# A change to a kernel

A Trainium2 kernel in Tile for eight cores. Each change is traced through the code before it is run; then its result is given, and at the end why.

## The inputs

From the reference program:

~~~python
D_MODEL = 1024
BATCH = 1
SEQ = 256
DEPTH = 2
HEAD_DIM = 64
D_MIX = D_MODEL
D_CONV = D_MIX // 4
D_RWKV = D_MIX // 4
D_NSA = D_MIX - D_CONV - D_RWKV
CONV_WIDTH = 31
CONV_GROUPS = D_CONV // HEAD_DIM
CONV_EPS = 1e-5
RWKV_HEADS = D_RWKV // HEAD_DIM
LORA_W = 64
LORA_A = 64
LORA_G = 128
RWKV_GN_EPS = 64e-5
NSA_HEADS = D_NSA // HEAD_DIM
NSA_KV_HEADS = 2
NSA_GROUP = NSA_HEADS // NSA_KV_HEADS
CMP_BLOCK = 32
CMP_STRIDE = 16
CMP_HIDDEN = 2 * HEAD_DIM
SEL_BLOCK = 64
N_SEL = 16
WINDOW = 512
Q_BLOCK = 128
FORCE_SCORE = 1e4
NEG_INF = -1e30
PEER_HEADS = 8
PEER_KEYS = 128
PEER_TOPK = 16
PEER_QDIM = 256
N_EXPERTS = PEER_KEYS * PEER_KEYS
PEER_CHUNK = 128
RMS_EPS = 1e-6
N_CONV_IN = 2 * D_CONV
N_RWKV_IN = 3 * D_RWKV + LORA_W + LORA_A + LORA_G
N_Q_IN = D_NSA
N_KV_IN = 6 * NSA_KV_HEADS * HEAD_DIM
N_GATE_IN = 3 * NSA_HEADS
N_IN = N_CONV_IN + N_RWKV_IN + N_Q_IN + N_KV_IN + N_GATE_IN
kernel_name = 'hymba_conv_rwkv7_nsa_peer_adaln'
~~~

The reference program's inputs, by name, type and shape, before any split over the cores:

~~~text
x: bfloat16 [1, 256, 1024]
c: bfloat16 [1, 1024]
ada_w: bfloat16 [2, 1024, 6144]
ada_b: bfloat16 [2, 6144]
norm1_g: bfloat16 [2, 1024]
norm2_g: bfloat16 [2, 1024]
w_in: bfloat16 [2, 1024, 2840]
conv_dw_w: bfloat16 [2, 31, 1, 256]
conv_dw_b: bfloat16 [2, 256]
conv_gn_g: bfloat16 [2, 256]
conv_gn_b: bfloat16 [2, 256]
rwkv_mu: bfloat16 [2, 1024]
rwkv_w0: bfloat16 [2, 256]
rwkv_w_up: bfloat16 [2, 64, 256]
rwkv_a0: bfloat16 [2, 256]
rwkv_a_up: bfloat16 [2, 64, 256]
rwkv_g_up: bfloat16 [2, 128, 256]
rwkv_k_k: bfloat16 [2, 256]
rwkv_k_a: bfloat16 [2, 256]
rwkv_r_k: bfloat16 [2, 4, 64]
rwkv_ln_g: bfloat16 [2, 256]
rwkv_ln_b: bfloat16 [2, 256]
nsa_ck_pos: bfloat16 [2, 32, 64]
nsa_ck_w1: bfloat16 [2, 2048, 128]
nsa_ck_w2: bfloat16 [2, 128, 64]
nsa_cv_pos: bfloat16 [2, 32, 64]
nsa_cv_w1: bfloat16 [2, 2048, 128]
nsa_cv_w2: bfloat16 [2, 128, 64]
w_out: bfloat16 [2, 1024, 1024]
peer_wq: bfloat16 [2, 1024, 2048]
peer_k1: bfloat16 [2, 128, 128]
peer_k2: bfloat16 [2, 128, 128]
peer_u: bfloat16 [2, 16384, 1024]
peer_v: bfloat16 [2, 16384, 1024]
final_g: bfloat16 [1024]
~~~

## The kernel

This version passes the check below. Parts that the changes do not touch are left out, as marked.

~~~python
import math
import ml_dtypes
import numpy as np
import concourse.bass as bass
from concourse import mybir
F = mybir.ActivationFunctionType
OP = mybir.AluOpType
AX = mybir.AxisListType
BF = mybir.dt.bfloat16
# ... lines 10 to 16 stand in the diff
L = 2
GROUPS = [list(range(8))]
NEG = -1e30
def input_shard_spec():
    return {
        "x": (None, EIGHT, None),
# ... lines 23 to 41 left out
    }
def _consts():
    i = np.arange(128)[:, None]
    j = np.arange(128)[None, :]
    same = (i // 64) == (j // 64)
    cols = {}
# ... lines 48 to 58 stand in the diff
        cols["cmp%d" % q] = np.where((16 * n + 31 <= i + 128 * q) & (n < 15), 0.0, NEG)
    cols["ident2"] = (i % 64) == np.arange(64)[None, :]
    cols["valid"] = np.where(i >= 31, 1.0, 0.0)
    cols["odd"] = np.zeros((128, 1))
    off, arrs, o = {}, [], 0
    for k, v in cols.items():
        v = np.asarray(v, dtype=np.float32)
        off[k] = (o, o + v.shape[1])
        o += v.shape[1]
        arrs.append(v)
    return off, np.ascontiguousarray(np.concatenate(arrs, axis=1).astype(ml_dtypes.bfloat16))
def kernel(tc, ins, outs):
    nc = tc.nc
    V, S, P, PE, SP = nc.vector, nc.scalar, nc.gpsimd, nc.tensor, nc.sync
# ... lines 73 to 83 stand in the diff
        tc.tile_pool(name="act", bufs=1) as act,
        tc.tile_pool(name="tmp", bufs=2) as tmp,
        tc.tile_pool(name="psum", bufs=4, space=bass.MemoryType.PSUM) as psum,
    ):
        def ps(shape, dt=F32, name="ps"):
            return psum.tile(shape, dt, tag="ps", name=name)
        def pq(shape, dt=F32, name="pq"):
            return psum.tile(shape, dt, tag="pq", bufs=2, name=name)
        def pc_(shape, dt=F32, name="pt"):
            return psum.tile(shape, dt, tag="pt", bufs=2, name=name)
# ... lines 94 to 100 left out
        gate_dma = [None, 0]
# ... lines 102 to 117 left out
        SP.dma_start(out=xr[:], in_=ins["x"][0])
        crow = cst.tile([8, 128], BF, name="crow")
        SP.dma_start(out=crow[:], in_=ins["c"][0].rearrange("(a b) -> a b", b=128))
        row = lambda nm: ins[nm].rearrange("l (a b) -> (l a) b", b=128)
        r128 = cst.tile([44, 128], BF, name="r128")
        NC = carr.shape[1]
        cb = cst.tile([128, NC], BF, name="cb")
        SP.dma_start(out=cb[:], in_=table[:, :])
        def C(name, rows=slice(0, 128)):
            a, b = off[name]
            return cb[rows, a:b]
        ident = C("ident")
        ident16 = cst.tile([128, 128], HF, name="ident16")
# ... lines 131 to 138 left out
        SP.dma_start(out=r128[0:16, :], in_=row("norm1_g"))
        SP.dma_start(out=r128[32:44, :], in_=row("ada_b"))
        SP.dma_start(out=r128[16:32, :], in_=row("norm2_g"))
# ... lines 142 to 168 left out
        def load_win(l):
            w = {}
            wi = ins["w_in"][l].rearrange("(a p) n -> p a n", p=128)
            wc = wts.tile([128, 8, 1027], BF, name="wc")
            def col(dst, n, start):
                pre(wc[:, :, dst : dst + n], wi[:, :, bass.ds(start, n)])
            pre(wc[:, :, 128:256], wi[:, :, 1280:1408])
            if l == 0:
                small_a()
            col(64, 64, hd64 + 768)
            up = wts.tile([128, 3, 64], BF, name="up")
            P.memset(up[:], 0.0)
            pre(up[0:64, 0, :], ins["rwkv_w_up"][l])
# ... lines 182 to 205 stand in the diff
            prow = wts.tile([32, 2, 64], BF, name="prow")
            for k, nm in enumerate(("ck", "cv")):
                pre(prow[:, k, :], ins["nsa_%s_pos" % nm][l])
                pre(w2[:, k, :], ins["nsa_%s_w2" % nm][l])
            for k, nm in enumerate(("ck", "cv")):
                vv = ins["nsa_%s_w1" % nm][l].rearrange("(a p) n -> p a n", p=128)
                for q in range(2):
                    pre(w1[:, k, 8 * q : 8 * q + 8, :], vv[:, 8 * q : 8 * q + 8, :])
            w.update(w1=w1, w2=w2, prow=prow)
        def load_wo(l, w):
            wo = wts.tile([128, 8, 1024], BF, tag="wo", name="wo")
# ... lines 217 to 222 left out
        def load_q(l, w):
# ... lines 224 to 227 left out
            kk = wts.tile([128, 2, 128], BF, name="kk")
            pre(kk[:, 0, :], ins["peer_k1"][l])
            pre(kk[:, 1, :], ins["peer_k2"][l])
            w.update(wq=wq, kk=kk)
        def last_pe():
            return last_on(mybir.EngineType.PE)
        def last_on(engine):
            return next(i for i in reversed(nc.cur_bb.bb.instructions) if i.engine == engine)
# ... lines 236 to 256 stand in the diff
            for q in range(4):
                pre(un[:, q, :], uv[:, 4 * j4 + q, :])
            w.setdefault("un", []).append(un)
        def load_v(l, w):
            vt = wts.tile([128, 16, 1024], BF, tag="vt", name="vt")
# ... lines 262 to 266 left out
        V.tensor_copy(iota8[:], C("iota").unsqueeze(2).to_broadcast([128, 128, 8]))
# ... lines 268 to 270 left out
        V.tensor_copy(onesf[:], C("same"))
        meanf = cst.tile([128, 128], F32, name="meanf")
        V.tensor_scalar(out=meanf[:], in0=onesf[:], scalar1=1.0 / 64.0, scalar2=None, op0=OP.mult)
# ... lines 274 to 282 left out
        one = eps[:, 4:5]
# ... lines 284 to 288 left out
        SP.dma_start(out=par[:, 0:1], in_=parrow[bass.ds(pid, 1), :].rearrange("a (p o) -> (a p) o", o=1))
        V.tensor_scalar(out=par[:, 1:2], in0=par[:, 0:1], scalar1=-1.0, scalar2=1.0, op0=OP.mult, op1=OP.add)
# ... lines 291 to 296 left out
        pt = ps([128, 8], BF)
# ... lines 298 to 304 left out
        pt = ps([128, 256], BF)
        for d in range(8):
            PE.transpose(pt[:, 32 * d : 32 * d + 32], xr[:, 128 * d : 128 * d + 128], ident[0:32, 0:32])
        xT = act.tile([128, 8, 32], F32, tag="xT", bufs=2, name="xT")
        V.tensor_copy(xT[:].rearrange("p a b -> p (a b)"), pt[:])
        c128 = cst.tile([128, 44], F32, name="c128")
        def c128_make():
            pt = pq([128, 44], BF)
            PE.transpose(pt[:], r128[:], ident[0:44, 0:44])
            V.tensor_copy(c128[:], pt[:])
        cx = {}
        def ca_make():
            tc.keep_in_program_order(V.tensor_copy(ra[0:14, 64:128], ra[0:14, 0:64]))
            pt = pq([128, 36], BF)
            tc.keep_in_program_order(PE.transpose(pt[:], ra[:], ident[0:36, 0:36]))
            ca = cst.tile([128, 36], F32, name="ca")
            V.tensor_copy(ca[:], pt[:])
            om = cst.tile([128, 36], F32, name="om")
# ... lines 323 to 326 left out
        def cb_make():
            tc.keep_in_program_order(V.tensor_copy(rb[0:12, 64:128], rb[0:12, 0:64]))
            pt = pq([128, 96], BF)
# ... lines 330 to 339 left out
        mods = []
        nxw = []
        def mod_mm(l, pin=False):
            pm = pq([128, 6])
            for n in range(6):
                for k in range(8):
                    it = PE.matmul(pm[:, n : n + 1], lhsT=ada[l][:, k, 128 * n : 128 * n + 128], rhs=cs[:, k : k + 1],
# ... lines 347 to 378 left out
        def norm(xT, gs, sh, odt=HF):
# ... lines 380 to 397 left out
        def group_norm(xs, ei, pool):
# ... lines 399 to 404 left out
            rs = tmp.tile([128, 128], F32, tag="t128", bufs=8, name="grs")
            S.activation(rs[:], vv[:], F.Ln, bias=eps[:, ei : ei + 1])
            S.activation(rs[:], rs[:], F.Exp, scale=-0.5)
            return pxc, rs
        def layer(l, xT, w):
            mv, gs = mods[l]
            wc, up = w["wc"], w["up"]
            h = norm(xT, gs[:, 0:8], mv[:, 0:8])
            Hp = act.tile([128, 8, 288], HF, tag="H", bufs=1, name="H")
# ... lines 414 to 420 stand in the diff
            def proj(p, c0, n, lo, hi):
                for d in range(8):
                    it = PE.matmul(p, lhsT=wc[:, d, c0 : c0 + n], rhs=Hp[:, d, lo:hi], start=(d == 0), stop=(d == 7))
                    if d == 0:
                        first = it
                return first
            def rwkv():
                def mix(o, p, n, mu, om):
                    t = tmp.tile([128, n], F32, tag="t128" if n == 128 else "t256", bufs=8 if n == 128 else 3, name="mx")
                    S.activation(t[:], p[:, 0:n], F.Copy, scale=mu)
                    V.scalar_tensor_tensor(out=o, in0=p[:, 1 : n + 1], scalar=om, in1=t[:], op0=OP.mult, op1=OP.add)
                wa = act.tile([128, 256], F32, tag="sA", name="wa")
                p = ps([128, 257])
# ... lines 434 to 447 stand in the diff
                S.activation(sp[0:64, 1], wa[0:64, :], F.Exp, scale=-2.0)
                S.activation(sp[0:64, 1], sp[0:64, 1], F.Ln, bias=one[0:64])
                S.activation(sp[0:64, 1], sp[0:64, 1], F.Exp, scale=-1.0)
                V.tensor_copy(lo[64:128, :], wa[64:128, :])
                V.tensor_scalar(out=lo[0:64, :], in0=sp[0:64, 1], scalar1=2.0, scalar2=-1.0, op0=OP.mult, op1=OP.add)
                rkv_proj(0, 0)
                rkv_proj(2, 384)
                yield
                if l == 0:
                    cb_make()
                rT, kT, vT = rkv[:, 0, :], rkv[:, 1, :], rkv[:, 2, :]
# ... lines 459 to 496 left out
                AR = act.tile([128, 2, 128], BF, name="AR")
                BT = act.tile([128, 128], BF, name="BT")
                KT = act.tile([128, 128], BF, name="KT")
                BKV = act.tile([128, 3, 128], HF, name="BKV")
                ePv, eXv = ePx[:, :, 1:65], ePx[:, :, 0:64]
                eC = ePx[:, :, 64:65].to_broadcast([128, 2, 64])
                tb = T128("tb")
                tk = T128("tk")
                V.tensor_mul(tb[:], kk[:], aT[:])
                V.tensor_mul(tb[:], tb[:], eN[:])
                S.copy(BT[:], tb[:])
                V.scalar_tensor_tensor(out=c2(AR[:, 0]), in0=c2(kk[:]), scalar=-1.0, in1=eXv, op0=OP.mult, op1=OP.mult)
# ... lines 509 to 563 stand in the diff
                PE.transpose(pta[:], AR[:, 0, :], ident)
                V.tensor_copy(tm[:, 0].rearrange("p c k -> p (c k)"), pta[:])
                ptb = ps([128, 3, 128], HF)
                for k in range(3):
                    PE.transpose(ptb[:, k, :], BKV[:, k, :], ident16[:])
                S.copy(tm[:, 1:4].rearrange("p a c k -> p (a c k)"), ptb[:].rearrange("p a k -> p (a k)"))
                levels(4)
# ... lines 571 to 578 stand in the diff
                yield
                levels(16)
                yield
                bo = T128("bo")
                V.scalar_tensor_tensor(out=bo[:], in0=rT, scalar=v64(l, "r_k"), in1=ke[:], op0=OP.mult, op1=OP.mult)
# ... lines 584 to 591 stand in the diff
                PE.matmul(pb[:], lhsT=onesf[:], rhs=bo[:], start=True, stop=True)
                bonus = act.tile([128, 128], F32, name="bonus")
                V.tensor_mul(bonus[:], pb[:], vT)
                yield
                pG = [ps([128, 128]) for _ in range(3)]
                for ch in range(3):
                    c, s = ch // 2, half[ch % 2]
                    if ch:
                        PE.matmul(pG[ch][half[c], 0:64], lhsT=WU[s, c, 0:64], rhs=tm[s, 1, c, :], start=True, stop=True)
                    o = half[1 if ch else 0]
                    PE.matmul(pG[ch][o, 64:128], lhsT=tm[s, 1, c, :], rhs=WU[s, c, 64:128], start=True, stop=False)
                    PE.matmul(pG[ch][o, 64:128], lhsT=tm[s, 2, c, :], rhs=tm[s, 3, c, :], start=False, stop=True)
                GT = act.tile([128, 64], HF, name="GT")
                S1 = act.tile([128, 3, 64], HF, name="S1")
                P.memset(S1[:], 0.0)
                HH = act.tile([128, 2, 64], F32, name="HH")
                id2 = C("ident2")
                V.tensor_copy(S1[0:64, 0, :], pG[0][0:64, 64:128])
                V.scalar_tensor_tensor(out=GT[0:64, :], in0=id2[0:64], scalar=ePx[0:64, 1, 64:65], in1=pG[1][0:64, 0:64], op0=OP.mult, op1=OP.add)
                V.scalar_tensor_tensor(out=GT[64:128, :], in0=id2[64:128], scalar=ePx[64:128, 0, 64:65], in1=pG[2][64:128, 0:64], op0=OP.mult, op1=OP.add)
# ... lines 612 to 619 stand in the diff
                for k in range(2):
                    pS = ps([128, 64])
# ... lines 622 to 634 stand in the diff
                pxc, rs = group_norm(oR[:], 2, ps)
                yr = T128("yr")
                V.scalar_tensor_tensor(out=yr[:], in0=pxc[:], scalar=v64(l, "ln_g"), in1=rs[:], op0=OP.mult, op1=OP.mult)
                V.scalar_tensor_tensor(out=yr[:], in0=yr[:], scalar=v64(l, "ln_b"), in1=bonus[:], op0=OP.add, op1=OP.add)
                t2 = act.tile([128, 128], F32, name="yrg")
                V.scalar_tensor_tensor(out=t2[:], in0=yr[:], scalar=par[:, 1:2], in1=res["g"][:], op0=OP.mult, op1=OP.mult)
                res["yr"] = t2
            def rgate():
                xg = act.tile([128, 256], F32, tag="sB", name="xg")
                p = pq([128, 257])
                pin_after(proj(p[:], 256, 128, 31, 288), anchors[0])
                t = tmp.tile([128, 256], F32, tag="t256", bufs=3, name="mxg")
                S.activation(t[:], p[:, 0:256], F.Copy, scale=cx["ca"][:, 33 + 2 * l : 34 + 2 * l])
                V.scalar_tensor_tensor(out=xg[:], in0=p[:, 1:257], scalar=cx["om"][:, 33 + 2 * l : 34 + 2 * l], in1=t[:], op0=OP.mult, op1=OP.add)
# ... lines 649 to 660 left out
            def conv():
                dg = cx["dg%d" % l]
                pval = ps([128, 256])
                pin_after(proj(pval[:], 768, 128, 32, 288), anchors[1])
                cg = tmp.tile([64, 256], F32, tag="t256", bufs=3, name="cg")
                S.activation(cg[:], pval[64:128, :], F.Exp, scale=-1.0)
                S.activation(cg[:], cg[:], F.Ln, bias=one[0:64])
                S.activation(cg[:], cg[:], F.Exp, scale=-1.0)
                yield
                u2 = act.tile([128, 288], HF, name="u2")
                P.memset(u2[:], 0.0)
                V.tensor_mul(u2[0:64, 30:286], pval[0:64, :], cg[:])
                P.tensor_copy(u2[64:128, 29:285], u2[0:64, 30:286])
                yield
                pc = ps([128, 128])
                for c in range(2):
                    for m in range(16):
                        PE.matmul(pc[half[c], :], lhsT=dg[:, m, :], rhs=u2[:, 2 * m + 128 * c : 2 * m + 128 * c + 128], start=(m == 0), stop=(m == 15))
                yc = T128("yc")
                S.activation(yc[:], pc[:], F.Identity, bias=v64(l, "dw_b"))
                yield
                pxc, rs = group_norm(yc[:], 1, ps)
                yield
                yn = act.tile([128, 128], F32, name="yn")
                V.scalar_tensor_tensor(out=yn[:], in0=pxc[:], scalar=v64(l, "gn_g"), in1=rs[:], op0=OP.mult, op1=OP.mult)
                V.tensor_scalar(out=yn[:], in0=yn[:], scalar1=v64(l, "gn_b"), scalar2=None, op0=OP.add)
                yield
                ye = act.tile([128, 128], F32, name="ye")
                S.activation(ye[:], yn[:], F.Exp, scale=-1.0)
                S.activation(ye[:], ye[:], F.Ln, bias=one)
                S.activation(ye[:], ye[:], F.Exp, scale=-1.0)
                yield
                V.tensor_mul(ye[:], ye[:], yn[:])
                res["ye"] = ye
            mixT = act.tile([128, 256], HF, name="mixT")
            def nsa():
# ... lines 697 to 703 stand in the diff
                proj(pk[:], 512, 128, 32, 288)
                KK = act.tile([128, 256], HF, name="KK")
                S.copy(KK[:], pk[:])
                yield
                vk = act.tile([128, 2, 128], HF, name="vk")
                gt = act.tile([128, 2, 3], F32, name="gt")
                p = pq([128, 2, 131])
                for q in range(2):
                    for d in range(8):
                        PE.matmul(p[:, q, :], lhsT=H[:, d, 128 * q : 128 * q + 128], rhs=wc[:, d, 896:1027], start=(d == 0), stop=(d == 7))
                S.copy(vk[:], p[:, :, 0:128])
                S.activation(gt[:], p[:, :, 128:131], F.Exp, scale=-1.0)
                S.activation(gt[:], gt[:], F.Ln, bias=one)
# ... lines 717 to 722 stand in the diff
                for k in range(2):
                    pin_after(PE.transpose(ppos[:, k, :], w["prow"][:, k, :], ident[0:32, 0:32]), anchors[5])
                Z = act.tile([128, 2, 290], HF, name="Z")
                P.memset(Z[:, :, 254:290], 0.0)
                V.tensor_copy(Z[0:64, :, 256:288], ppos[:])
                V.tensor_copy(Z[64:128, :, 256:287], ppos[:, :, 1:32])
                pz2 = pc_([128, 256])
                pin_after(proj(pz2[:], 640, 128, 32, 288), anchors[5])
                for k in range(2):
                    r0 = 64 * k
                    S.copy(Z[0:64, k, 0:256], pz2[r0 : r0 + 64, :])
# ... lines 734 to 736 left out
                for k in range(2):
                    for m in range(16):
                        it = PE.matmul(ph[:, k, :], lhsT=w["w1"][:, k, m, :], rhs=Z[:, k, 2 * m : 2 * m + 257 : 16], start=(m == 0), stop=(m == 15))
# ... lines 740 to 746 left out
                he = tmp.tile([128, 2, 15], F32, name="he")
                S.activation(he[:], hh_[:], F.Exp, scale=-1.0)
                S.activation(he[:], he[:], F.Ln, bias=one)
                S.activation(he[:], he[:], F.Exp, scale=-1.0)
                hidc = tmp.tile([128, 2, 16], HF, name="hidc")
                V.memset(hidc[:], 0.0)
                V.tensor_mul(hidc[:, :, 0:15], he[:], hh_[:])
                yield
                p2 = pc_([64, 80])
                PE.matmul(p2[:, 0:16], lhsT=w["w2"][:, 0, :], rhs=hidc[:, 0], start=True, stop=True)
                PE.matmul(p2[0:16, 16:80], lhsT=hidc[:, 1], rhs=w["w2"][:, 1, :], start=True, stop=True)
# ... lines 758 to 801 stand in the diff
                yield
                ppc = pq([16, 2, 128], HF)
                for q in range(2):
                    PE.transpose(ppc[:, q, :], Pm[:, q, 0, 0:16], ident16[:])
                V.tensor_copy(PT[0:16, 6:8, :], ppc[:])
                pON = pq([64, 256])
                for q in range(2):
                    ents = [(1 + i // (q + 1), i % (q + 1), 2 * q + i) for i in range(2 * (q + 1))]
                    for i, (b, kt, ix) in enumerate(ents):
                        PE.matmul(pON[:, 128 * q : 128 * q + 128], lhsT=vk[:, kt, 64 * (b - 1) : 64 * b], rhs=PT[:, ix, :], start=(i == 0), stop=False)
# ... lines 812 to 842 stand in the diff
            po = ps([128, 8, 32])
# ... lines 844 to 861 stand in the diff
            kTt = act.tile([128, 2, 128], BF, name="kTt")
            for k in range(2):
                PE.transpose(pkt[:, k, :], w["kk"][:, k, :], ident)
            V.tensor_copy(kTt[:], pkt[:])
            qT = act.tile([128, 2, 256], HF, tag="tm", name="qT")
            for k in range(2):
                p = ps([128, 256])
                for d in range(8):
                    PE.matmul(p[:], lhsT=w["wq"][:, d, 128 * k : 128 * k + 128], rhs=H2[:, d, :], start=(d == 0), stop=(d == 7))
                S.copy(qT[:, k, :], p[:])
            io8 = iota8[:].unsqueeze(2).to_broadcast([128, 128, 2, 8])
# ... lines 873 to 893 left out
            def route(q):
# ... lines 895 to 904 left out
                it = V.tensor_tensor(out=cand[:], in0=tv[:, 0, :].unsqueeze(2).to_broadcast([128, 16, 16]),
# ... lines 906 to 909 left out
                nm = tmp.tile([128, 1], F32, name="nm")
# ... lines 911 to 963 left out
            for j2 in range(8):
                p = psum.tile([128, 2, 2, 128], F32, tag="pt", bufs=2, name="pt")
                for jj in range(2):
                    for d in range(8):
                        it = PE.matmul(p[:, jj], lhsT=w["uT"][:, 2 * j2 + jj, d, :], rhs=H2[:, d, :].rearrange("p (t two) -> p two t", two=2),
                                       start=(d == 0), stop=(d == 7))
                        if j2 == 6 and jj == 0 and d == 0:
                            pin_after(it, gate_pe)
                S.activation(hid[:, 2 * j2 : 2 * j2 + 2], p[:], F.Gelu)
            x2 = act.tile([128, 8, 32], F32, tag="xT", bufs=2, name="xT")
            P2s = act.tile([128, 2, 8, 8, 16], BF, tag="m8", bufs=3, name="P2")
            RRs = act.tile([128, 2, 8, 128], BF, tag="m8", bufs=3, name="RR")
            for q in range(2):
                for j4 in range(4):
# ... lines 978 to 993 stand in the diff
                    mod_fin(1, nxt[0])
                pr_ = ps([128, 128])
                for rr in range(8):
                    PE.matmul(pr_[:], lhsT=ident, rhs=RRs[:, q, rr, :], start=(rr == 0), stop=(rr == 7))
                t4 = tmp.tile([128, 8, 16], F32, tag="t128", bufs=8, name="t4")
# ... lines 999 to 1014 stand in the diff
        for d in range(8):
            PE.transpose(pf[:, 128 * d : 128 * d + 128], hf[:, d, :], ident)
        of = act.tile([32, 1024], BF, tag="xo", name="of")
        V.tensor_copy(of[:], pf[:])
        OF = wts.tile([32, 8, 1024], BF, tag="vt", name="OF")
        allg(OF[:], of[:], "R p f -> S p R f")
        SP.dma_start(out=out[0].rearrange("(r t) d -> t r d", r=8), in_=OF[:])
~~~

## The check

Each version is built for the chip and then run in the instruction-level simulator with its race detector on. The run must end, and the outputs must be finite and agree with the reference within bounds. A version can fail by a data race, a semaphore race, a deadlock, NaN or inf, wrong values, a read of memory that it has not written, or a refusal by the build. The simulator fills memory that was never written with NaN and refuses most reads of bytes that still belong to an earlier tile. Tile gives a tile its slot at its first write; tiles of one tag take their slots in the order in which the code first writes them, while other ready work may be reordered; a deadlock over slots is found when the kernel is built.

## Change 1, to the kernel above

~~~diff
--- before.py
+++ after.py
@@ -10,7 +10,6 @@
 HF = mybir.dt.float16
 F32 = mybir.dt.float32
 U32 = mybir.dt.uint32
-DBG = None
 EIGHT = ("core_a", "core_b", "hbm")
 FOUR = ("core_a", "core_b")
 T = 256
@@ -48,11 +47,12 @@
     cols["ident"] = (i == j)
     cols["iota"] = np.broadcast_to(j, (128, 128))
     cols["same"] = same
-    cols["strict"] = same & (i < j)
-    cols["incl"] = same & (i <= j)
+    ii, jj = i % 64, np.arange(64)[None, :]
+    cols["strict"] = ii < jj
+    cols["incl"] = ii <= jj
     for b in (1, 2, 4, 8, 16, 32):
-        cols["lev%d" % b] = ((i // (2 * b)) == (j // (2 * b))) & (i // b % 2 == 0) & (j // b % 2 == 1)
-    cols["lev1T"] = cols["lev1"].T
+        cols["lev%d" % b] = ((ii // (2 * b)) == (jj // (2 * b))) & (ii // b % 2 == 0) & (jj // b % 2 == 1)
+    cols["lev1T"] = ((ii // 2) == (jj // 2)) & (ii % 2 == 1) & (jj % 2 == 0)
     cols["causal"] = np.where(j > i, NEG, 0.0)
     n = np.arange(16)[None, :]
     for q in range(2):
@@ -73,11 +73,6 @@
     out = outs[0]
     off, carr = _consts()
     table = nc.inline_tensor(carr)
-    def tap(name, ap, dt=None):
-        if DBG is None:
-            return
-        t = DBG(name, ap.shape, dt or ap.dtype)
-        SP.dma_start(out=t[tuple(slice(None) for _ in ap.shape)], in_=ap)
     with (
         tc.tile_pool(name="cst", bufs=1) as cst,
         tc.tile_pool(name="wts", bufs=1) as wts,
@@ -182,24 +177,26 @@
             pre(up[64:128, 1, :], ins["rwkv_a_up"][l])
             pre(up[:, 2, :], ins["rwkv_g_up"][l])
             w["up"] = up
+            w["wc"] = wc
             col(0, 64, hd64 + 512)
             col(384, 64, hd64 + 1024)
             pre(wc[:, :, 256:384], wi[:, :, 1408:1536])
             if l == 0:
                 small_b()
+            yield w
             col(448, 64, pid64 + 1536)
             for k, b in enumerate((2304, 2560)):
                 col(512 + 64 * k, 64, g64 + b)
             col(768, 64, hd64)
             col(832, 64, hd64 + 256)
             col(896, 64, g64 + 2432)
+            yield w
             col(960, 64, g64 + 2688)
             for k in range(3):
                 pre(wc[:, :, 1024 + k : 1025 + k], wi[:, :, bass.ds(pid + (2816 + 8 * k), 1)])
             for k, b in enumerate((2048, 2176)):
                 col(640 + 64 * k, 64, g64 + b)
-            w["wc"] = wc
-            return w
+            yield w
         def load_cmp(l, w):
             w1 = wts.tile([128, 2, 16, 128], BF, tag="w1", name="w1")
             w2 = wts.tile([128, 2, 64], BF, name="w2")
@@ -236,21 +233,17 @@
         def pin_after(it, anchor):
             tc.add_manual_dep(it.ins, anchor.name,
                               mybir.DependencyInfo(mybir.DependencyClass.NoSync, mybir.DependencyReason.DATA), reason="order")
-        def load_u(l, w, anchors):
-            uT = wts.tile([128, 16, 8, 128], BF, tag="uT", name="uT")
-            w["uT"] = uT
-            for j4 in range(4):
-                for jj in range(4):
-                    t = psum.tile([128, 1024], BF, tag="pt", bufs=2, name="pt")
-                    for d in range(8):
-                        it = PE.transpose(t[:, 128 * d : 128 * d + 128], w["un"][j4][:, jj, 128 * d : 128 * d + 128], ident)
-                        if d == 0:
-                            pin_after(it, anchors[min(j4, len(anchors) - 1)])
-                    o = uT[:, 4 * j4 + jj].rearrange("p a b -> p (a b)")
-                    V.tensor_copy(o[:, 0:512], t[:, 0:512])
-                    S.copy(o[:, 512:1024], t[:, 512:1024])
-                if j4 == 0:
-                    load_un(l, w, 3)
+        def u_group(w, g, anchor):
+            if g == 0:
+                w["uT"] = wts.tile([128, 16, 8, 128], BF, tag="uT", name="uT")
+            t = psum.tile([128, 1024], BF, tag="pt", bufs=2, name="pt")
+            for d in range(8):
+                it = PE.transpose(t[:, 128 * d : 128 * d + 128], w["un"][g // 4][:, g % 4, 128 * d : 128 * d + 128], ident)
+                if d == 0:
+                    pin_after(it, anchor)
+            o = w["uT"][:, g].rearrange("p a b -> p (a b)")
+            V.tensor_copy(o[:, 0:512], t[:, 0:512])
+            S.copy(o[:, 512:1024], t[:, 512:1024])
         def load_un(l, w, j4):
             uv = ins["peer_u"][l].rearrange("(a p) d -> p a d", p=128)
             un = act.tile([128, 4, 1024], BF, tag="m8", bufs=3, name="un")
@@ -414,7 +407,10 @@
             V.memset(Hp[:, :, 0:32], 0.0)
             H = Hp[:, :, 32:288]
             allg(H, h[:], "R p a t -> S p a (R t)")
-            tap("H%d" % l, H)
+            if l:
+                n_pe = last_pe()
+                u_group(w, 2, n_pe)
+                u_group(w, 3, n_pe)
             half = [slice(0, 64), slice(64, 128)]
             T128 = lambda name, dt=F32: tmp.tile([128, 128], dt, tag="t128" if dt == F32 else "h128", bufs=8 if dt == F32 else 3, name=name)
             res = {}
@@ -434,14 +430,18 @@
                 proj(p[:], 128, 128, 31, 288)
                 if l == 0:
                     ca_make()
+                else:
+                    gate_dma[:] = [last_pe(), 3]
+                    load_cmp(l, w)
                 mix(wa[:], p, 256, cx["ca"][:, 32 + 2 * l : 33 + 2 * l], cx["om"][:, 32 + 2 * l : 33 + 2 * l])
                 rkv = act.tile([128, 3, 128], F32, name="rkv")
-                pr3 = ps([128, 3, 129])
+                pr3 = [None] * 3
                 def rkv_proj(j, col):
+                    pr3[j] = ps([128, 129])
                     for c in range(2):
-                        proj(pr3[half[c], j, :], col, 64, 31 + 128 * c, 160 + 128 * c)
+                        proj(pr3[j][half[c], :], col, 64, 31 + 128 * c, 160 + 128 * c)
                     k = 3 * l + j
-                    mix(rkv[:, j, :], pr3[:, j, :], 128, cx["ca"][:, k : k + 1], cx["om"][:, k : k + 1])
+                    mix(rkv[:, j, :], pr3[j], 128, cx["ca"][:, k : k + 1], cx["om"][:, k : k + 1])
                 rkv_proj(1, 64)
                 lo = act.tile([128, 256], HF, name="lo")
                 sp = act.tile([128, 2, 256], F32, name="sp")
@@ -509,55 +509,60 @@
                 V.tensor_mul(c2(AR[:, 1]), c2(rT), ePv)
                 V.tensor_mul(tk[:], ke[:], eN[:])
                 S.copy(KT[:], tk[:])
-                MN = act.tile([128, 2, 2, 256], HF, tag="p2", name="MN")
+                cs_ = [(c, s) for c in range(2) for s in range(2)]
+                tk64 = [slice(0, 64), slice(64, 128)]
+                MN = act.tile([128, 2, 2, 2, 64], HF, tag="p2", name="MN")
                 a0_, _ = off["strict"]
-                mask2 = cb[:, a0_ : a0_ + 256]
-                pA = [ps([128, 2, 256]) for _ in range(2)]
-                pM = [ps([128, 128]) for _ in range(2)]
-                for c in range(2):
-                    hs = half[c]
-                    PE.matmul(pA[c][:, 0, :], lhsT=BT[hs, :], rhs=AR[hs].rearrange("p a t -> p (a t)"), start=True, stop=True)
-                    PE.matmul(pM[c][:], lhsT=AR[hs, 0, :], rhs=BT[hs, :], start=True, stop=True)
-                for c in range(2):
-                    hs = half[c]
-                    PE.matmul(pA[c][:, 1, :], lhsT=KT[hs, :], rhs=AR[hs].rearrange("p a t -> p (a t)"), start=True, stop=True)
-                X = [None, None]
+                mask2 = cb[:, a0_ : a0_ + 128].rearrange("p (a t) -> p a t", t=64).unsqueeze(1).to_broadcast([128, 2, 2, 64])
+                cc2 = lambda nm: C(nm).unsqueeze(1).to_broadcast([128, 2, 64])
+                pB, pM, pK = ps([128, 2, 2, 64]), ps([128, 2, 64]), ps([128, 2, 2, 64])
+                for c, s in cs_:
+                    PE.matmul(pB[half[s], c], lhsT=BT[half[c], tk64[s]], rhs=AR[half[c], :, tk64[s]], start=True, stop=True)
+                for c, s in cs_:
+                    PE.matmul(pM[half[s], c], lhsT=AR[half[c], 0, tk64[s]], rhs=BT[half[c], tk64[s]], start=True, stop=True)
+                for c, s in cs_:
+                    PE.matmul(pK[half[s], c], lhsT=KT[half[c], tk64[s]], rhs=AR[half[c], :, tk64[s]], start=True, stop=True)
                 NL = {}
                 for b in (2, 4, 8, 16, 32):
-                    NL[b] = act.tile([128, 2, 128], HF, name="NL%d" % b)
-                for c in range(2):
-                    V.tensor_mul(MN[:, c, 0], pA[c][:, 0], mask2)
-                    X[c] = act.tile([128, 2, 128], HF, tag="X%d" % c, bufs=2, name="X")
-                    V.tensor_mul(X[c][:, 0], pM[c][:], C("lev1T"))
-                    V.tensor_mul(X[c][:, 1], MN[:, c, 0, 0:128], C("lev1"))
-                    V.tensor_add(X[c][:], X[c][:], ident16[:].unsqueeze(1).to_broadcast([128, 2, 128]))
-                for b in (2, 4, 8, 16, 32):
-                    (V if b == 2 else P).tensor_mul(NL[b][:], MN[:, :, 0, 0:128], C("lev%d" % b).unsqueeze(1).to_broadcast([128, 2, 128]))
-                for c in range(2):
-                    V.tensor_mul(MN[:, c, 1], pA[c][:, 1], mask2)
+                    NL[b] = act.tile([128, 2, 64], HF, name="NL%d" % b)
+                X = act.tile([128, 2, 2, 64], HF, tag="X", bufs=2, name="X")
+                V.tensor_mul(X[:, :, 1], pB[:, :, 0], cc2("lev1"))
+                V.tensor_mul(X[:, :, 0], pM[:], cc2("lev1T"))
+                V.tensor_mul(NL[2][:], pB[:, :, 0], cc2("lev2"))
+                V.tensor_add(X[:].rearrange("p c k t -> p (c k) t"), X[:].rearrange("p c k t -> p (c k) t"),
+                             C("ident2").unsqueeze(1).to_broadcast([128, 4, 64]))
+                V.tensor_mul(MN[:, :, 0], pB[:], mask2)
+                for b in (4, 8, 16, 32):
+                    P.tensor_mul(NL[b][:], MN[:, :, 0, 0], cc2("lev%d" % b))
+                V.tensor_mul(MN[:, :, 1], pK[:], mask2)
                 yield
                 V.tensor_mul(c2(BKV[:, 0]), c2(tb[:]), eC)
                 V.tensor_mul(c2(BKV[:, 1]), c2(tk[:]), eC)
                 S.copy(BKV[:, 2], vT)
                 tm = act.tile([128, 4, 2, 64], HF, tag="tm", name="tm")
                 def levels(b):
-                    Pc, pXc = [None] * 2, [None] * 2
+                    nonlocal X
+                    PI = tmp.tile([128, 2, 64], HF, name="PI")
                     for c in range(2):
-                        pP = ps([128, 128])
-                        PE.matmul(pP[:], lhsT=NL[b][:, c, :], rhs=X[c][:, 0], start=True, stop=False)
-                        PE.matmul(pP[:], lhsT=ident16[:], rhs=ident16[:], start=False, stop=True)
-                        PI = tmp.tile([128, 128], HF, tag="PI%d" % c, name="PI")
-                        (S.copy if c else V.tensor_copy)(PI[:], pP[:])
-                        Pc[c] = PI
+                        pP = ps([128, 64])
+                        for s in range(2):
+                            PE.matmul(pP[half[s], :], lhsT=NL[b][half[s], c, :], rhs=X[half[s], c, 0, :], start=True, stop=(c == 0))
+                            if c:
+                                PE.matmul(pP[half[s], :], lhsT=ident16[half[s], tk64[s]], rhs=ident16[half[s], tk64[s]], start=False, stop=True)
+                        if c:
+                            S.copy(PI[:, c], pP[:])
+                        else:
+                            V.tensor_add(PI[:, c], pP[:], C("ident2"))
+                    X2 = act.tile([128, 2, 2, 64], HF, tag="X", bufs=2, name="X")
                     for c in range(2):
-                        pX = ps([128, 2, 128])
-                        PE.matmul(pX[:, 1], lhsT=Pc[c][:], rhs=X[c][:, 1], start=True, stop=True)
-                        if b < 32:
-                            PE.matmul(pX[:, 0], lhsT=X[c][:, 1], rhs=Pc[c][:], start=True, stop=True)
-                        X2 = act.tile([128, 2, 128], HF, tag="X%d" % c, bufs=2, name="X")
+                        pX = ps([128, 2, 64])
+                        for s in range(2):
+                            PE.matmul(pX[half[s], 1], lhsT=PI[half[s], c, :], rhs=X[half[s], c, 1, :], start=True, stop=True)
+                            if b < 32:
+                                PE.matmul(pX[half[s], 0], lhsT=X[half[s], c, 1, :], rhs=PI[half[s], c, :], start=True, stop=True)
                         lo_ = 0 if b < 32 else 1
-                        (S.copy if c else V.tensor_copy)(X2[:, lo_:2], pX[:, lo_:2])
-                        X[c] = X2
+                        (S.copy if c else V.tensor_copy)(X2[:, c, lo_:2], pX[:, lo_:2])
+                    X = X2
                 levels(2)
                 yield
                 pta = ps([128, 128], BF)
@@ -571,8 +576,8 @@
                 yield
                 AY = act.tile([128, 2, 128], HF, name="AY")
                 pY = ps([128, 2, 64])
-                for c in range(2):
-                    PE.matmul(pY[:, c, :], lhsT=MN[:, c, 1, 0:128], rhs=tm[:, 3, c, :], start=True, stop=True)
+                for c, s in cs_:
+                    PE.matmul(pY[half[s], c, :], lhsT=MN[half[s], c, 1, 0], rhs=tm[half[s], 3, c, :], start=True, stop=True)
                 V.tensor_copy(AY[:, :, 64:128], pY[:])
                 P.tensor_copy(AY[:, :, 0:64], tm[:, 0])
                 levels(8)
@@ -584,8 +589,8 @@
                 levels(32)
                 yield
                 pWU = ps([128, 2, 128])
-                for c in range(2):
-                    PE.matmul(pWU[:, c, :], lhsT=X[c][:, 1], rhs=AY[:, c, :], start=True, stop=True)
+                for c, s in cs_:
+                    PE.matmul(pWU[half[s], c, :], lhsT=X[half[s], c, 1], rhs=AY[half[s], c, :], start=True, stop=True)
                 WU = act.tile([128, 2, 128], HF, name="WU")
                 V.tensor_copy(WU[:], pWU[:])
                 pb = ps([128, 128])
@@ -612,8 +617,8 @@
                 S.copy(HH[64:128, 0, :], pG[1][64:128, 64:128])
                 S.copy(HH[64:128, 1, :], pG[2][64:128, 64:128])
                 pQ = ps([128, 128])
-                for c in range(2):
-                    PE.matmul(pQ[half[c], :], lhsT=WU[:, c, 0:64], rhs=MN[:, c, 0, 128:256], start=True, stop=True)
+                for c, s in cs_:
+                    PE.matmul(pQ[half[c], tk64[s]], lhsT=WU[half[s], c, 0:64], rhs=MN[half[s], c, 0, 1], start=True, stop=True)
                 QT = act.tile([128, 128], HF, name="QT")
                 V.tensor_add(QT[:], pQ[:], AR[:, 1])
                 yield
@@ -622,13 +627,12 @@
                     PE.matmul(pS[64:128, :], lhsT=GT[half[k], :], rhs=S1[half[k], k, :], start=True, stop=True)
                     V.tensor_add(S1[64:128, k + 1, :], pS[64:128, :], HH[64:128, k, :])
                 pO = ps([128, 128])
-                for c in range(2):
-                    o = half[c]
-                    PE.matmul(pO[o, :], lhsT=WU[:, c, 64:128], rhs=MN[:, c, 0, 128:256], start=True, stop=False)
-                    PE.matmul(pO[o, :], lhsT=tm[:, 3, c, :], rhs=MN[:, c, 1, 128:256], start=False, stop=False)
-                    if c == 1:
-                        PE.matmul(pO[o, 0:64], lhsT=S1[:, 1, :], rhs=QT[:, 0:64], start=False, stop=False)
-                    PE.matmul(pO[o, 64:128], lhsT=S1[:, 2 * c, :], rhs=QT[:, 64:128], start=False, stop=True)
+                for c, s in cs_:
+                    o = pO[half[c], tk64[s]]
+                    PE.matmul(o, lhsT=WU[half[s], c, 64:128], rhs=MN[half[s], c, 0, 1], start=(s == 0), stop=False)
+                    PE.matmul(o, lhsT=tm[half[s], 3, c, :], rhs=MN[half[s], c, 1, 1], start=False, stop=False)
+                for c, s in cs_[1:]:
+                    PE.matmul(pO[half[c], tk64[s]], lhsT=S1[:, 2 * c + s - 1, :], rhs=QT[:, tk64[s]], start=False, stop=(s == 1))
                 oR = T128("oR")
                 V.tensor_copy(oR[:], pO[:])
                 yield
@@ -697,7 +701,7 @@
                 p = pq([64, 256])
                 pin_after(proj(p[:], 448, 64, 32, 288), anchors[1])
                 QQ = act.tile([128, 256], HF, name="QQ")
-                S.copy(QQ[0:64, :], p[:])
+                S.activation(QQ[0:64, :], p[:], F.Copy, scale=0.125)
                 P.tensor_copy(QQ[64:128, :], QQ[0:64, :])
                 yield
                 pk = pq([128, 256])
@@ -717,6 +721,32 @@
                 S.activation(gt[:], gt[:], F.Exp, scale=-1.0)
                 V.tensor_mul(gt[:, 0, 0:1], gt[:, 0, 0:1], C("valid"))
                 yield
+                PT = act.tile([128, 8, 128], HF, tag="p3", name="PT")
+                mx = act.tile([128, 2, 2], F32, name="mx")
+                sm = act.tile([128, 2, 2], F32, name="sm")
+                Pm = act.tile([128, 2, 3, 256], HF, name="Pm")
+                for q in range(2):
+                    n = 128 * (q + 1)
+                    qs = slice(128 * q, 128 * q + 128)
+                    src_ = pq([128, 2, n])
+                    for b in range(2):
+                        PE.matmul(src_[:, b], lhsT=QQ[half[b], qs], rhs=KK[half[b], 0:n], start=True, stop=False)
+                        PE.matmul(src_[:, b, n - 128 : n], lhsT=ident, rhs=C("causal"), start=False, stop=True)
+                    V.reduce_max(out=mx[:, q], in_=src_[:], axis=AX.X, negate=True)
+                    for b in range(2):
+                        S.activation(Pm[:, q, 1 + b, 0:n], src_[:, b], F.Exp, bias=mx[:, q, b : b + 1], accum_out=sm[:, q, b : b + 1])
+                    yield
+                    V.reciprocal(sm[:, q], sm[:, q])
+                    V.tensor_mul(sm[:, q], sm[:, q], gt[:, q, 1:3])
+                    for b in range(2):
+                        V.tensor_scalar(out=Pm[:, q, 1 + b, 0:n], in0=Pm[:, q, 1 + b, 0:n], scalar1=sm[:, q, b : b + 1], scalar2=None, op0=OP.mult)
+                    nb = 2 * (q + 1)
+                    ppt = pq([128, nb, 128], HF)
+                    for i in range(nb):
+                        b, kt = 1 + i // (q + 1), i % (q + 1)
+                        PE.transpose(ppt[:, i, :], Pm[:, q, b, 128 * kt : 128 * kt + 128], ident16[:])
+                    (S.copy if q else V.tensor_copy)(PT[:, 2 * q : 2 * q + nb, :], ppt[:])
+                    yield
                 kcT = act.tile([64, 16], HF, name="kcT")
                 vc = act.tile([16, 64], HF, name="vc")
                 ppos = pc_([64, 2, 32], BF)
@@ -758,44 +788,15 @@
                 V.tensor_copy(kcT[:], p2[:, 0:16])
                 V.tensor_copy(vc[:], p2[0:16, 16:80])
                 yield
-                PT = act.tile([128, 8, 128], HF, tag="p3", name="PT")
-                mx = act.tile([128, 2, 3], F32, name="mx")
-                sm = act.tile([128, 2, 3], F32, name="sm")
-                Pm = act.tile([128, 2, 3, 256], HF, name="Pm")
-                for q in range(2):
-                    n = 128 * (q + 1)
-                    qs = slice(128 * q, 128 * q + 128)
-                    for b in (1, 2):
-                        rr = half[b - 1]
-                        src_ = pq([128, 256])
-                        PE.matmul(src_[:, 0:n], lhsT=QQ[rr, qs], rhs=KK[rr, 0:n], start=True, stop=False)
-                        PE.matmul(src_[:, n - 128 : n], lhsT=ident, rhs=C("causal"), start=False, stop=True)
-                        m1 = mx[:, q, b : b + 1]
-                        V.reduce_max(out=m1, in_=src_[:, 0:n], axis=AX.X)
-                        V.tensor_scalar(out=m1, in0=m1, scalar1=-0.125, scalar2=None, op0=OP.mult)
-                        S.activation(Pm[:, q, b, 0:n], src_[:, 0:n], F.Exp, scale=0.125, bias=m1, accum_out=sm[:, q, b : b + 1])
-                        yield
-                    V.reciprocal(sm[:, q, 1:3], sm[:, q, 1:3])
-                    V.tensor_mul(sm[:, q, 1:3], sm[:, q, 1:3], gt[:, q, 1:3])
-                    for b in (1, 2):
-                        V.tensor_scalar(out=Pm[:, q, b, 0:n], in0=Pm[:, q, b, 0:n], scalar1=sm[:, q, b : b + 1], scalar2=None, op0=OP.mult)
-                    nb = 2 * (q + 1)
-                    ppt = pq([128, nb, 128], HF)
-                    for i in range(nb):
-                        b, kt = 1 + i // (q + 1), i % (q + 1)
-                        PE.transpose(ppt[:, i, :], Pm[:, q, b, 128 * kt : 128 * kt + 128], ident16[:])
-                    (S.copy if q else V.tensor_copy)(PT[:, 2 * q : 2 * q + nb, :], ppt[:])
-                    yield
                 pcm = pq([128, 2, 16])
                 for q in range(2):
                     PE.matmul(pcm[:, q, :], lhsT=QQ[0:64, 128 * q : 128 * q + 128], rhs=kcT[:], start=True, stop=False)
                     PE.matmul(pcm[:, q, :], lhsT=ident, rhs=C("cmp%d" % q), start=False, stop=True)
                 mc = tmp.tile([128, 2], F32, name="mc")
                 sc_ = tmp.tile([128, 2], F32, name="scm")
-                V.reduce_max(out=mc[:], in_=pcm[:], axis=AX.X)
-                V.tensor_scalar(out=mc[:], in0=mc[:], scalar1=-0.125, scalar2=None, op0=OP.mult)
+                V.reduce_max(out=mc[:], in_=pcm[:], axis=AX.X, negate=True)
                 for q in range(2):
-                    S.activation(Pm[:, q, 0, 0:16], pcm[:, q, :], F.Exp, scale=0.125, bias=mc[:, q : q + 1], accum_out=sc_[:, q : q + 1])
+                    S.activation(Pm[:, q, 0, 0:16], pcm[:, q, :], F.Exp, bias=mc[:, q : q + 1], accum_out=sc_[:, q : q + 1])
                 V.reciprocal(sc_[:], sc_[:])
                 V.tensor_mul(sc_[:], sc_[:], gt[:, :, 0])
                 V.tensor_mul(Pm[:, :, 0, 0:16], Pm[:, :, 0, 0:16], sc_[:].unsqueeze(2).to_broadcast([128, 2, 16]))
@@ -812,31 +813,30 @@
                     PE.matmul(pON[:, 128 * q : 128 * q + 128], lhsT=vc[:], rhs=PT[0:16, 6 + q, :], start=False, stop=True)
                 S.copy(mixT[0:64, :], pON[:])
             anchors, late = [], []
-            cg_ = conv()
+            cg_, ng_ = conv(), nsa()
             for _ in rwkv():
                 anchors.append(last_pe())
                 if len(anchors) == 1:
-                    if l:
-                        gate_dma[:] = [anchors[0], 3]
-                        load_cmp(l, w)
-                    load_un(l, w, 0)
                     if l == 0:
+                        load_un(l, w, 0)
                         load_wo(l, w)
                     load_un(l, w, 1)
                     load_un(l, w, 2)
                     if l:
                         load_wo(l, w)
+                        load_un(l, w, 3)
                 if len(anchors) >= 4:
                     next(cg_, None)
+                if len(anchors) >= (3 if l else 4):
+                    next(ng_, None)
                 if len(anchors) == 6:
                     for _ in rgate():
                         pass
-            for _ in nsa():
+            for _ in ng_:
                 late.append(last_pe())
             for c in range(2):
                 V.scalar_tensor_tensor(out=mixT[64:128, 128 * c : 128 * c + 128], in0=res["ye"][half[c], :], scalar=par[half[c], 0:1],
                                        in1=res["yr"][half[c], :], op0=OP.mult, op1=OP.add)
-            tap("mixT%d" % l, mixT[:])
             mix_pe = last_pe()
             Mx = act.tile([128, 8, 32], HF, name="Mx")
             a2a(Mx[:], mixT[:], "R p (S t) -> S p R t")
@@ -844,18 +844,31 @@
             for d in range(8):
                 for c in range(8):
                     PE.matmul(po[:, d, :], lhsT=w["wo"][:, c, 128 * d : 128 * d + 128], rhs=Mx[:, c, :], start=(c == 0), stop=(c == 7))
-            load_u(l, w, [anchors[11], late[-2], mix_pe, last_pe()])
+            po_pe = last_pe()
+            if l == 0:
+                for g, an in enumerate([anchors[11]] * 5 + [late[-2]] * 2 + [mix_pe] * 3 + [po_pe] * 6):
+                    u_group(w, g, an)
+                    if g == 3:
+                        load_un(l, w, 3)
+            else:
+                for g, an in enumerate([anchors[6], anchors[7], anchors[8], anchors[9], mix_pe, mix_pe, mix_pe, po_pe]):
+                    u_group(w, 4 + g, an)
             load_q(l, w)
             if l == 0:
                 load_ada(1)
                 nxt = mod_mm(1, pin=True)
             load_v(l, w)
+            if l == 0:
+                win1 = load_win(1)
+                nxw.append(next(win1))
             x1 = act.tile([128, 8, 32], F32, tag="xT", bufs=2, name="xT")
             t3 = tmp.tile([128, 8, 32], F32, tag="t256", bufs=3, name="t3")
             V.tensor_mul(t3[:], po[:], bt(mv[:, 16:24]))
             V.tensor_add(x1[:], xT[:], t3[:])
-            tap("x1_%d" % l, x1[:])
             h2 = norm(x1, gs[:, 8:16], mv[:, 24:32])
+            if l:
+                for g in range(12, 16):
+                    u_group(w, g, last_pe())
             H2 = act.tile([128, 8, 288], HF, tag="H", bufs=1, name="H")[:, :, 32:288]
             allg(H2, h2[:], "R p a t -> S p a (R t)")
             pkt = ps([128, 2, 128], BF)
@@ -978,16 +991,21 @@
                     js = slice(4 * j4, 4 * j4 + 4)
                     hv = hid[:, js, q, :].rearrange("p j (r t) -> p j r t", t=16)
                     V.tensor_mul(hv, hv, GRs[q][:, js])
-                if l == 0 and q == 1:
-                    gate_dma[:] = [last_pe(), 3]
-                    nxw.append(load_win(1))
                 for d4 in range(2):
                     p = pq([128, 4, 128])
                     for dd in range(4):
                         d = 4 * d4 + dd
                         for j in range(16):
                             PE.matmul(p[:, dd, :], lhsT=w["vt"][:, j, 128 * d : 128 * d + 128], rhs=hid[:, j, q, :], start=(j == 0), stop=(j == 15))
+                        if l == 0 and q == 0 and d == 0:
+                            gate_dma[:] = [last_pe(), 3]
+                            next(win1)
+                        if l == 0 and q == 1 and d == 0:
+                            gate_dma[:] = [last_pe(), 3]
+                            next(win1)
+                            load_un(1, nxw[0], 0)
                     V.tensor_copy(P2s[:, q, :, 4 * d4 : 4 * d4 + 4, :], p[:].rearrange("p d (r t) -> p r d t", t=16))
+                v_pe = last_pe()
                 ex = (nxt[0][:], nxt[1][:], "R p a -> S p R a") if l == 0 and q == 0 else None
                 a2a(RRs[:, q], P2s[:, q].rearrange("p r d t -> p (r d t)"), "R p (S f) -> S p R f", ex)
                 if ex:
@@ -999,16 +1017,19 @@
                 V.tensor_mul(t4[:], pr_[:].rearrange("p (a t) -> p a t", t=16), mv[:, 40:48].unsqueeze(2).to_broadcast([128, 8, 16]))
                 V.tensor_add(x2[:, :, q:32:2], x1[:, :, q:32:2], t4[:])
             tc.keep_in_program_order(S.preload_act_table_set("natural_log_exp_and_others"))
-            tap("x2_%d" % l, x2[:])
+            if l == 0:
+                u_group(nxw[0], 0, v_pe)
+                u_group(nxw[0], 1, v_pe)
             return x2
         m0 = mod_mm(0)
         allg(m0[0][:], m0[1][:], "R p a -> S p R a")
         mod_fin(0, m0[0])
-        tap("mod0", mods[0][0])
         for l in range(L):
-            w = nxw[0] if l else load_win(l)
             if l == 0:
-                load_cmp(l, w)
+                *_, w = load_win(0)
+                load_cmp(0, w)
+            else:
+                w = nxw[0]
             xT = layer(l, xT, w)
         hf = norm(xT, cx["cb"][:, 32:40], None, BF)
         pf = ps([32, 1024], BF)
~~~

### Trace

1. Hunks in order.
 - `DBG` and `tap` go.
 - Masks shrink from 128 to 64 columns, indexed by `i % 64`.
 - `load_win` becomes a generator with four yields; `w["wc"]` is set earlier.
 - `load_u` becomes `u_group` (tags `uT`, `pt`).
 - Layer 1 starts groups 2 and 3 after its all-gather.
 - `pr3` becomes three `ps` tiles, and layer 1 calls `load_cmp` there.
 - The RWKV chunk algebra goes from 128x128 block matrices to 64x64 blocks: `pB`, `pM`, `pK`, `X`, `NL`, `PI`, `pP`, `pX`, `pY`, `pWU`, `pQ`, `pO`.
 - NSA scales the query by 0.125, merges two scores into one `src_` tile, and moves both of these branches ahead of compression.
 - The driver interleaves `nsa()` with `rwkv()`, and loads move (tag `m8`, `wc`, `up`).

2. Masks. `off["strict"]` to +128 covers `strict` (64) and `incl` (64), which are adjacent in dict order, so `mask2` viewed as (a, 64) is [128, 2, 2, 64] after broadcast and matches `MN[:, :, 0]`. `lev1T` is the transpose within a 64-block: row odd, column even. `ident2` is `(i % 64) == t`, right for both halves. `c2` is not touched. This closes on shapes.

3. Values of the block algebra. `pB[half[s], c]` gets BT block transposed times AR: 64 rows, 2x64 columns, for head half c and chunk s. The old mask zeroed off-diagonal chunk blocks (`same &`), so only these blocks mattered. `levels` computes P = NL^T X0 + I, then X1' = P^T X1 and X0' = X1^T P, as before per block. At b = 32 only `X[..., 1]` is written, and `pWU` reads only `X[half[s], c, 1]`. No unwritten read.

4. `pO` flags. For c=0: s=0 first matmul has `start=True` on partitions 0-63, clearing the bank's bits there; s=1 has `start=False` in columns 64-127, whose bits are clear, so it overwrites. The next matmuls add. For c=1 the start clears partitions 64-127 only. Then `cs_[1:]` adds the state, `S1[:, 2*c+s-1]` being indices 0, 1, 2. This agrees with the old 0 for (0,1), 1 for (1,0), 2 for (1,1). Values close.

5. Row tiles. An operand on partitions `half[c]` uses a 64-row tile of the array; the output's partitions choose the column tile. Question: does any PSUM tile now take writes from two row tiles on the same partitions?
 `pB` first, with `cs_` = (0,0), (0,1), (1,0), (1,1):
 - (0,0): `BT[0:64]`, rows 0-63, writes `pB[0:64, 0]`.
 - (0,1): rows 0-63, writes `pB[64:128, 0]`.
 - (1,0): `BT[64:128]`, rows 64-127, writes `pB[0:64, 1]`.
 - (1,1): rows 64-127, writes `pB[64:128, 1]`.
 `pB` is 2*2*64*4 = 1024 bytes a partition, one bank. So (0,0) and (1,0) write one bank and the same quadrants from different row tiles, and so do (0,1) and (1,1). The columns are disjoint, which does not help: the conflict is by bank and quadrant.

6. Does anything order them? Between (0,1) and (1,0) there is no full-height matmul and no wait. The Trainium skill's TensorE page says that matmuls on different row groups run concurrently, starting about 4 ns apart; each here streams 128 columns, far longer. Completion in program order does not separate the streams. The PSUM page says that different row tiles cannot access one bank at the same time, that software must synchronize them, and that such writes into one bank and quadrant raised a collision error at four or more columns. Here there are 128. Tile gives two TensorE instructions queue order only, and it names different row tiles in one bank as the exception, asking for a PSUM tile per row tile. The suspicion stands.

7. The removed code respected this: `pA = [ps([128, 2, 256]) for _ in range(2)]` and `pM` held one tile per c, so each row tile had its own bank. The kept `pG` also has three tiles, one for each change of row tile. The fault follows from the rules in step 6; these lines only agree with them.

8. The same test on the other tiles.
 - `pM[half[s], c]` and `pK[half[s], c]`: rows `half[c]`, so the same fault.
 - `pQ[half[c], tk64[s]]`: rows `half[s]`; s=0 then s=1 into the same partitions, adjacent in issue. Same fault.
 - `pO`: same pattern; the two matmuls of s=0 are followed at once by s=1.
 - `pP`, `pX`, `pY`, `pWU`: rows `half[s]` write partitions `half[s]`; each quadrant sees one row tile. Clean.
 - `src_[:, b]`: b=0 rows 0-63, then a full-height `ident` matmul, then b=1 rows 64-127. The full matmul shares rows with both neighbours, so the two halves are not side by side. On the chip this is likely less exposed.

9. `src_` size: n=256 gives 2*256*4 = 2048 bytes, exactly a bank. b=0's start clears the bank and its group is finished by `ident` before b=1's start clears the bits again. Finished data stay. Scale: `QQ` carries 0.125, `reduce_max(negate=True)` gives the negative maximum as bias; `pcm` follows with the same `QQ`. The causal mask is now unscaled but still about -1e30. Closes.

10. Slots of `m8`, three buffers. Layer 0: un0, un1, un2 fill them; un3 takes un0's after groups 0-3, emitted before `load_un(l, w, 3)`. The two `GG` tiles take un1's and un2's, P2 takes un3's, RR the first `GG`'s. `load_un(1, nxw[0], 0)` at q=1 takes the second `GG`'s, freed by the q=1 multiplies with `GRs[1]` earlier. Layer 1's un1 and un2 take P2's and RR's after the last exchange; un3 takes layer 1 un0's, whose groups 0-3 precede it. No cycle seen. `uT` is rewritten at the end of layer 0, after the `hid` matmuls.

11. `win1`: the first `next` allocates `wc` and `up`, whose layer-0 readers precede it; the second and third run at d == 0 for q=0 and q=1. That leaves the generator at its third yield, with the body up to `col(896, 64, g64 + 2432)` executed. The lines after it (`col(960...)`, the three gate columns, `col(640...)`) need a fourth `next`.

12. Correction to the count: first yield is `yield w` after `small_b`, second after `col(896...)`, third is the final one. There are three yields, not four. The call after `load_v` reaches the first, q=0 the second, q=1 the third. All of `wc` is loaded. `*_, w = load_win(0)` drains it for layer 0. Closes.

13. `late[-2]` needs two yields left in `ng_` after the RWKV loop in layer 0. Yields may stand in lines left out of both generators, so the count cannot be formed; it stays a small risk. `anchors[5]` is used only in the fourth NSA stage or later, when at least six anchors exist.

14. Weighing: the block values, flags and slots trace through. The deciding fault is `pB`, met in layer 0 and repeated in `pM`, `pK`, `pQ` and `pO`: unordered TensorE writes from two row tiles into one bank and quadrant. It does not depend on the schedule, since those matmuls have queue order only. The forecast is a PSUM bank conflict reported as a race; the remaining doubt is whether the check models concurrent row tiles.

Verdict before the run: it fails with a data race (chance of passing: 25 in 100).

### Result

The version failed with a data race.

~~~text
concourse.bass_interp.WorkerRaceCondition: Worker process crashed during simulation: 1 (exit code 1), 2 (exit code 1), 3 (exit code 1), 4 (exit code 1), 5 (exit code 1), 6 (exit code 1), 7 (exit code 1), 8 (exit code 1)
Worker 1 raised bass_rust.PsumBankConflict: PSUM bank conflict (core 0): PE WRITE(ps_491) and the earlier PE WRITE(ps_491) both use PSUM bank 3, partitions 0-31, and nothing orders them: the earlier instruction is PE instruction #311 and engine PE is only synchronized with PE instructions through #289. PSUM collision: two Tensor Engine matmuls from different row tiles (stationary operands at SBUF partitions 0 and 64, tiling mode 64x64) write the same PSUM bank quadrant (partitions 0-63 and 0-63) without ordering. The PE array runs different row tiles of one tiling mode concurrently; on trn2 th [cut]
Prior Instruction I-494 :  PE Matmult out=[dt.float32@ps_491_set:[[256, 64], [1, 128]]] in=[dt.bfloat16@AR_477_set:[[256, 64], [128, 2], [1, 64]], dt.bfloat16@BT_478_set:[[128, 64], [1, 64]]] start_tensor_calc=True stop_tensor_calc=True tile_size=(64, 64) tile_position=(0, 0) ldweights=False  layer=timed_kernel
Current Instruction I-496 :  PE Matmult out=[dt.float32@ps_491_set+128:[[256, 64], [1, 128]]] in=[dt.bfloat16@AR_477_set+16384:[[256, 64], [128, 2], [1, 64]], dt.bfloat16@BT_478_set+8192:[[128, 64], [1, 64]]] start_tensor_calc=True stop_tensor_calc=True tile_size=(64, 64) tile_position=(64, 0) ldweights=False  layer=timed_kernel
Prior Instruction Traceback:
File "kernel.py", line 1033, in kernel
xT = layer(l, xT, w)
File "kernel.py", line 817, in layer
for _ in rwkv():
File "kernel.py", line 520, in rwkv
PE.matmul(pB[half[s], c], lhsT=BT[half[c], tk64[s]], rhs=AR[half[c], :, tk64[s]], start=True, stop=True)
Current Instruction Traceb
~~~

## Why change 1 failed

Another version passed the same check. Against the failing version (the hunks that bear on the fault; 2 others are left out):

~~~diff
--- before.py
+++ after.py
@@ -513,28 +513,30 @@
                 tk64 = [slice(0, 64), slice(64, 128)]
                 MN = act.tile([128, 2, 2, 2, 64], HF, tag="p2", name="MN")
                 a0_, _ = off["strict"]
-                mask2 = cb[:, a0_ : a0_ + 128].rearrange("p (a t) -> p a t", t=64).unsqueeze(1).to_broadcast([128, 2, 2, 64])
+                mask2 = cb[:, a0_ : a0_ + 128].rearrange("p (a t) -> p a t", t=64)
                 cc2 = lambda nm: C(nm).unsqueeze(1).to_broadcast([128, 2, 64])
-                pB, pM, pK = ps([128, 2, 2, 64]), ps([128, 2, 64]), ps([128, 2, 2, 64])
+                pA = [ps([128, 5, 64]) for _ in range(2)]
                 for c, s in cs_:
-                    PE.matmul(pB[half[s], c], lhsT=BT[half[c], tk64[s]], rhs=AR[half[c], :, tk64[s]], start=True, stop=True)
+                    PE.matmul(pA[c][half[s], 0:2], lhsT=BT[half[c], tk64[s]], rhs=AR[half[c], :, tk64[s]], start=True, stop=True)
                 for c, s in cs_:
-                    PE.matmul(pM[half[s], c], lhsT=AR[half[c], 0, tk64[s]], rhs=BT[half[c], tk64[s]], start=True, stop=True)
+                    PE.matmul(pA[c][half[s], 2], lhsT=AR[half[c], 0, tk64[s]], rhs=BT[half[c], tk64[s]], start=True, stop=True)
                 for c, s in cs_:
-                    PE.matmul(pK[half[s], c], lhsT=KT[half[c], tk64[s]], rhs=AR[half[c], :, tk64[s]], start=True, stop=True)
+                    PE.matmul(pA[c][half[s], 3:5], lhsT=KT[half[c], tk64[s]], rhs=AR[half[c], :, tk64[s]], start=True, stop=True)
                 NL = {}
                 for b in (2, 4, 8, 16, 32):
                     NL[b] = act.tile([128, 2, 64], HF, name="NL%d" % b)
                 X = act.tile([128, 2, 2, 64], HF, tag="X", bufs=2, name="X")
-                V.tensor_mul(X[:, :, 1], pB[:, :, 0], cc2("lev1"))
-                V.tensor_mul(X[:, :, 0], pM[:], cc2("lev1T"))
-                V.tensor_mul(NL[2][:], pB[:, :, 0], cc2("lev2"))
-                V.tensor_add(X[:].rearrange("p c k t -> p (c k) t"), X[:].rearrange("p c k t -> p (c k) t"),
-                             C("ident2").unsqueeze(1).to_broadcast([128, 4, 64]))
-                V.tensor_mul(MN[:, :, 0], pB[:], mask2)
+                for c in range(2):
+                    V.tensor_mul(X[:, c, 1], pA[c][:, 0], C("lev1"))
+                    V.tensor_mul(X[:, c, 0], pA[c][:, 2], C("lev1T"))
+                    V.tensor_add(X[:, c], X[:, c], C("ident2").unsqueeze(1).to_broadcast([128, 2, 64]))
+                    V.tensor_mul(NL[2][:, c], pA[c][:, 0], C("lev2"))
+                for c in range(2):
+                    V.tensor_mul(MN[:, c, 0], pA[c][:, 0:2], mask2)
                 for b in (4, 8, 16, 32):
                     P.tensor_mul(NL[b][:], MN[:, :, 0, 0], cc2("lev%d" % b))
-                V.tensor_mul(MN[:, :, 1], pK[:], mask2)
+                for c in range(2):
+                    V.tensor_mul(MN[:, c, 1], pA[c][:, 3:5], mask2)
                 yield
                 V.tensor_mul(c2(BKV[:, 0]), c2(tb[:]), eC)
                 V.tensor_mul(c2(BKV[:, 1]), c2(tk[:]), eC)
@@ -616,25 +618,28 @@
                 V.scalar_tensor_tensor(out=GT[64:128, :], in0=id2[64:128], scalar=ePx[64:128, 0, 64:65], in1=pG[2][64:128, 0:64], op0=OP.mult, op1=OP.add)
                 S.copy(HH[64:128, 0, :], pG[1][64:128, 64:128])
                 S.copy(HH[64:128, 1, :], pG[2][64:128, 64:128])
-                pQ = ps([128, 128])
-                for c, s in cs_:
-                    PE.matmul(pQ[half[c], tk64[s]], lhsT=WU[half[s], c, 0:64], rhs=MN[half[s], c, 0, 1], start=True, stop=True)
+                pQ = [ps([128, 64]) for _ in range(2)]
                 QT = act.tile([128, 128], HF, name="QT")
-                V.tensor_add(QT[:], pQ[:], AR[:, 1])
+                for s in range(2):
+                    for c in range(2):
+                        PE.matmul(pQ[s][half[c], :], lhsT=WU[half[s], c, 0:64], rhs=MN[half[s], c, 0, 1], start=True, stop=True)
+                    V.tensor_add(QT[:, tk64[s]], pQ[s][:], AR[:, 1, tk64[s]])
                 yield
                 for k in range(2):
                     pS = ps([128, 64])
                     PE.matmul(pS[64:128, :], lhsT=GT[half[k], :], rhs=S1[half[k], k, :], start=True, stop=True)
                     V.tensor_add(S1[64:128, k + 1, :], pS[64:128, :], HH[64:128, k, :])
-                pO = ps([128, 128])
-                for c, s in cs_:
-                    o = pO[half[c], tk64[s]]
-                    PE.matmul(o, lhsT=WU[half[s], c, 64:128], rhs=MN[half[s], c, 0, 1], start=(s == 0), stop=False)
-                    PE.matmul(o, lhsT=tm[half[s], 3, c, :], rhs=MN[half[s], c, 1, 1], start=False, stop=False)
+                pO = [ps([128, 64]) for _ in range(2)]
+                for s in range(2):
+                    for c in range(2):
+                        o = pO[s][half[c], :]
+                        PE.matmul(o, lhsT=WU[half[s], c, 64:128], rhs=MN[half[s], c, 0, 1], start=True, stop=False)
+                        PE.matmul(o, lhsT=tm[half[s], 3, c, :], rhs=MN[half[s], c, 1, 1], start=False, stop=(c + s == 0))
                 for c, s in cs_[1:]:
-                    PE.matmul(pO[half[c], tk64[s]], lhsT=S1[:, 2 * c + s - 1, :], rhs=QT[:, tk64[s]], start=False, stop=(s == 1))
+                    PE.matmul(pO[s][half[c], :], lhsT=S1[:, 2 * c + s - 1, :], rhs=QT[:, tk64[s]], start=False, stop=True)
                 oR = T128("oR")
-                V.tensor_copy(oR[:], pO[:])
+                S.copy(oR[:, tk64[0]], pO[0][:])
+                V.tensor_copy(oR[:, tk64[1]], pO[1][:])
                 yield
                 pxc, rs = group_norm(oR[:], 2, ps)
                 yr = T128("yr")
~~~

The message's pair is in `pB[half[s], c]`. With `cs_` in the order (0,0), (0,1), (1,0), (1,1), I-494 is c=0, s=0: stationary `BT` at partition 0, tile position (0, 0). I-496 is c=1, s=0: stationary at partition 64, tile position (64, 0), with the output 2*64 = 128 elements further along. Both write partitions 0-63 of one tile of 2*2*64*4 = 1024 bytes, so one bank. Only (0,1) lies between them, and PE is synchronized with itself only through #289, while the earlier write is #311.

The deciding rule is on the TensorE and PSUM pages of the Trainium skill and in the message: row tiles of one tiling mode run concurrently and must not write one bank and quadrant unordered. Disjoint columns do not help. Tile gives two TensorE instructions queue order only, with row tiles as its named exception.

The old code took `pA` and `pM` per partition half c. The repair does so again: `pA = [ps([128, 5, 64]) for _ in range(2)]` holds only matmuls from `half[c]` in tile c. `pQ[s]` and `pO[s]` likewise separate the `half[s]` row tiles. This cures the fault. A chip would be harmed too: the PSUM page measured error 1004 for such writes at four or more columns, and these have 128.

The trace in hindsight. The forecast was right. Steps 5 and 6 decided it, naming the reported pair as (0,0) and (1,0). Step 1's "four yields" is false: the diff prints three. Step 3's "head half c" is false as well: `rkv_proj` fills `half[c]` from the same 64 weight columns with tokens from 128*c on, so c is a half of the sequence; the block algebra it checks is not affected. Step 11's "needs a fourth `next`" and its stop after `col(896, ...)` are false: the third `next` runs the remaining loads and reaches the last yield, as step 12 corrects. The further faults of step 8 in `pM`, `pK`, `pQ` and `pO` were not run; the passing version has none of them. Its claim that `src_` is "less exposed" is a guess about the chip, which the simulator run does not settle. Step 13's `late[-2]` rests on left-out lines, but the run settles it: the index is taken while the kernel is traced, and the run reached the simulator. The result settles step 14's doubt: the checker models concurrent row tiles.

To carry over. When a full-height matmul is split into 64-row blocks, list for each PSUM tile the start partition of every stationary operand beside the output partitions; writes from different row tiles of one tiling mode into one bank and quadrant need separate PSUM tiles, or a wait or an explicit drain between them, even at disjoint columns.
